# Expert phase start-up: a new gather and transpose path for the first token block, with the Pool queue's gather and add order revised

A Trainium2 kernel in raw Bass, reviewed for correctness before it was run.

## The reference

~~~python
import jax, jax.numpy as jnp
from jax import lax
import numpy as np
D_MODEL = 1024
BATCH = 1
SEQ = 2048
DEPTH = 1
DEC_BATCH = 8
DEC_SEQ = 1
PAST_LEN = 16384
PAGE_SIZE = 128
N_HEADS = 8
N_KV_HEADS = 2
HEAD_DIM = 64
Q_GROUP = N_HEADS // N_KV_HEADS
ATTN_DIM = N_HEADS * HEAD_DIM
KV_DIM = N_KV_HEADS * HEAD_DIM
WINDOW = 128
ATTN_BLOCK = WINDOW
ROPE_THETA = 10000.0
ATTN_SCALE = HEAD_DIM ** -0.5
CONV_CH = D_MODEL - ATTN_DIM
CONV_WIDTH = 31
MIX_DIM = ATTN_DIM + CONV_CH
IN_DIM = ATTN_DIM + 2 * KV_DIM + 2 * CONV_CH
N_GROUPS = 4
EXPERTS_PER_GROUP = 8
N_EXPERTS = N_GROUPS * EXPERTS_PER_GROUP
TOP_K_IN_GROUP = 2
D_FF_EXPERT = 256
DISPATCH_BLOCK = 128
LN_EPS = 1e-5
NEG_INF = -1e30
ALPHA = (2.0 * DEPTH) ** 0.25
BETA = (8.0 * DEPTH) ** -0.25
kernel_name = "hymba_swa_sink_conformer_hiermoe_step"
def layer_norm(x, g, b):
    xf = x.astype(jnp.float32)
    mu = jnp.mean(xf, axis=-1, keepdims=True)
    var = jnp.mean(jnp.square(xf - mu), axis=-1, keepdims=True)
    y = (xf - mu) * lax.rsqrt(var + LN_EPS) * g.astype(jnp.float32) + b.astype(jnp.float32)
    return y.astype(x.dtype)
def rope(x, pos):
    half = HEAD_DIM // 2
    inv = ROPE_THETA ** (-jnp.arange(half, dtype=jnp.float32) / half)
    ang = pos.astype(jnp.float32)[:, None] * inv
    cos = jnp.cos(ang)[:, None, :]
    sin = jnp.sin(ang)[:, None, :]
    x1 = x[..., :half].astype(jnp.float32)
    x2 = x[..., half:].astype(jnp.float32)
    return jnp.concatenate([x1 * cos - x2 * sin, x2 * cos + x1 * sin], axis=-1).astype(x.dtype)
def window_mask(qpos, kpos):
    d = qpos[..., :, None] - kpos[..., None, :]
    return (d >= 0) & (d < WINDOW) & (kpos[..., None, :] >= 0)
def attend(q, k, v, mask, sinks):
    s = jnp.einsum('...qkgd,...skd->...kgqs', q, k).astype(jnp.float32) * ATTN_SCALE
    s = jnp.where(mask, s, NEG_INF)
    sink = jnp.broadcast_to(sinks.astype(jnp.float32).reshape(N_KV_HEADS, Q_GROUP, 1, 1), s.shape[:-1] + (1,))
    p = jax.nn.softmax(jnp.concatenate([s, sink], axis=-1), axis=-1)[..., :-1]
    return jnp.einsum('...kgqs,...skd->...qkgd', p.astype(v.dtype), v)
def banded_window_attention(q, k, v, sinks):
    b, t = q.shape[0], q.shape[1]
    nblk = t // ATTN_BLOCK
    qb = q.reshape(b, nblk, ATTN_BLOCK, N_KV_HEADS, Q_GROUP, HEAD_DIM)
    def band(z):
        zp = jnp.pad(z, ((0, 0), (ATTN_BLOCK, 0), (0, 0), (0, 0)))
        zp = zp.reshape(b, nblk + 1, ATTN_BLOCK, N_KV_HEADS, HEAD_DIM)
        return jnp.concatenate([zp[:, :-1], zp[:, 1:]], axis=2)
    qpos = jnp.arange(t).reshape(nblk, ATTN_BLOCK)
    kp_all = jnp.arange(-ATTN_BLOCK, t).reshape(nblk + 1, ATTN_BLOCK)
    kpos = jnp.concatenate([kp_all[:-1], kp_all[1:]], axis=-1)
    mask = window_mask(qpos, kpos)
    out = attend(qb, band(k), band(v), mask[:, None, None], sinks)
    return out.reshape(b, t, ATTN_DIM)
def cached_window_attention(q, keys, vals, pos, sinks):
    b, t = q.shape[0], q.shape[1]
    kpos = pos[0] - WINDOW + jnp.arange(WINDOW + t)
    mask = window_mask(pos, kpos)
    out = attend(q, keys, vals, mask[None, None, None], sinks)
    return out.reshape(b, t, ATTN_DIM)
def depthwise_causal_conv(u_ext, w, bias):
    y = lax.conv_general_dilated(u_ext, w[:, None, :].astype(u_ext.dtype), window_strides=(1,),
                                 padding='VALID', dimension_numbers=('NWC', 'WIO', 'NWC'),
                                 feature_group_count=CONV_CH)
    return y + bias
def hier_moe(x2d, w_rg, w_re, w1, w3, w2):
    n = x2d.shape[0]
    lg = jnp.einsum('nd,dg->ng', x2d, w_rg).astype(jnp.float32)
    p_group = jax.nn.softmax(lg, axis=-1)
    g_idx = jnp.argmax(lg, axis=-1)
    p_g = jnp.take_along_axis(p_group, g_idx[:, None], axis=-1)[:, 0]
    le = jnp.einsum('nd,dge->nge', x2d, w_re).astype(jnp.float32)
    le_sel = jnp.take_along_axis(le, g_idx[:, None, None], axis=1)[:, 0]
    top_v, top_i = lax.top_k(le_sel, TOP_K_IN_GROUP)
    gate = p_g[:, None] * jax.nn.softmax(top_v, axis=-1)
    expert = g_idx[:, None] * EXPERTS_PER_GROUP + top_i
    nk = n * TOP_K_IN_GROUP
    e_flat = expert.reshape(-1)
    tok = jnp.arange(nk) // TOP_K_IN_GROUP
    counts = jnp.zeros((N_EXPERTS,), jnp.int32).at[e_flat].add(1)
    padded = (counts + DISPATCH_BLOCK - 1) // DISPATCH_BLOCK * DISPATCH_BLOCK
    pad_end = jnp.cumsum(padded)
    pad_start = pad_end - padded
    start = jnp.cumsum(counts) - counts
    order = jnp.argsort(e_flat, stable=True)
    e_sorted = e_flat[order]
    dest_sorted = pad_start[e_sorted] + (jnp.arange(nk) - start[e_sorted])
    dest = jnp.zeros((nk,), jnp.int32).at[order].set(dest_sorted.astype(jnp.int32))
    n_blocks = (nk + DISPATCH_BLOCK - 1) // DISPATCH_BLOCK + N_EXPERTS
    xbuf = jnp.zeros((n_blocks * DISPATCH_BLOCK, x2d.shape[1]), x2d.dtype).at[dest].set(x2d[tok])
    block_expert = jnp.clip(jnp.searchsorted(pad_end, jnp.arange(n_blocks) * DISPATCH_BLOCK, side='right'),
                            0, N_EXPERTS - 1)
    def run_block(args):
        xb, e = args
        h = jax.nn.silu(xb @ w1[e]) * (xb @ w3[e])
        return h @ w2[e]
    ybuf = lax.map(run_block, (xbuf.reshape(n_blocks, DISPATCH_BLOCK, -1), block_expert))
    y = ybuf.reshape(n_blocks * DISPATCH_BLOCK, -1)[dest].reshape(n, TOP_K_IN_GROUP, -1)
    return jnp.einsum('nk,nkd->nd', gate.astype(x2d.dtype), y)
def decoder_layer(x, pos, prev_k, prev_v, conv_prefix, w_in, b_in, sinks, conv_w, conv_b,
                  ln_conv_g, ln_conv_b, w_out, b_out, ln1_g, ln1_b, w_rg, w_re, w1, w3, w2,
                  ln2_g, ln2_b):
    nb, t, _ = x.shape
    proj = jnp.einsum('btd,de->bte', x, w_in) + b_in
    q, k, v, ca, cg = jnp.split(proj, [ATTN_DIM, ATTN_DIM + KV_DIM, ATTN_DIM + 2 * KV_DIM,
                                       ATTN_DIM + 2 * KV_DIM + CONV_CH], axis=-1)
    q = rope(q.reshape(nb, t, N_HEADS, HEAD_DIM), pos).reshape(nb, t, N_KV_HEADS, Q_GROUP, HEAD_DIM)
    k = rope(k.reshape(nb, t, N_KV_HEADS, HEAD_DIM), pos)
    v = v.reshape(nb, t, N_KV_HEADS, HEAD_DIM)
    if prev_k is None:
        attn = banded_window_attention(q, k, v, sinks)
        keys, vals = k, v
    else:
        keys = jnp.concatenate([prev_k, k], axis=1)
        vals = jnp.concatenate([prev_v, v], axis=1)
        attn = cached_window_attention(q, keys, vals, pos, sinks)
    new_k = keys[:, -WINDOW:]
    new_v = vals[:, -WINDOW:]
    u = ca * jax.nn.sigmoid(cg)
    u_ext = jnp.concatenate([conv_prefix, u], axis=1)
    conv = jax.nn.silu(layer_norm(depthwise_causal_conv(u_ext, conv_w, conv_b), ln_conv_g, ln_conv_b))
    new_conv = u_ext[:, -(CONV_WIDTH - 1):]
    mix = jnp.einsum('bte,ed->btd', jnp.concatenate([attn, conv], axis=-1), w_out) + b_out
    h = layer_norm(ALPHA * x + mix, ln1_g, ln1_b)
    f = hier_moe(h.reshape(nb * t, D_MODEL), w_rg, w_re, w1, w3, w2).reshape(nb, t, D_MODEL)
    y = layer_norm(ALPHA * h + f, ln2_g, ln2_b)
    return y, new_k, new_v, new_conv
def setup_inputs(seed: int = 0) -> dict:
    key = jax.random.key(seed)
    ks = jax.random.split(key, 24)
    def nrm(k, shape, scale):
        return jax.random.normal(k, shape, jnp.float32) * scale
    col_scale = jnp.ones((IN_DIM,), jnp.float32).at[ATTN_DIM + KV_DIM:ATTN_DIM + 2 * KV_DIM].set(BETA)
    return {
        "x_prompt": nrm(ks[0], (BATCH, SEQ, D_MODEL), 1.0),
        "x_sample": nrm(ks[1], (DEC_BATCH, DEC_SEQ, D_MODEL), 1.0),
        "cache_k": nrm(ks[2], (DEPTH, DEC_BATCH, WINDOW, N_KV_HEADS, HEAD_DIM), 1.0),
        "cache_v": nrm(ks[3], (DEPTH, DEC_BATCH, WINDOW, N_KV_HEADS, HEAD_DIM), 0.5),
        "state_conv": nrm(ks[4], (DEPTH, DEC_BATCH, CONV_WIDTH - 1, CONV_CH), 0.5),
        "w_in": nrm(ks[5], (DEPTH, D_MODEL, IN_DIM), D_MODEL ** -0.5) * col_scale,
        "b_in": nrm(ks[6], (DEPTH, IN_DIM), 0.02),
        "sinks": nrm(ks[7], (DEPTH, N_HEADS), 1.0),
        "conv_w": nrm(ks[8], (DEPTH, CONV_WIDTH, CONV_CH), CONV_WIDTH ** -0.5),
        "conv_b": nrm(ks[9], (DEPTH, CONV_CH), 0.02),
        "ln_conv_g": 1.0 + nrm(ks[10], (DEPTH, CONV_CH), 0.05),
        "ln_conv_b": nrm(ks[11], (DEPTH, CONV_CH), 0.02),
        "w_out": nrm(ks[12], (DEPTH, MIX_DIM, D_MODEL), MIX_DIM ** -0.5) * BETA,
        "b_out": nrm(ks[13], (DEPTH, D_MODEL), 0.02),
        "ln1_g": 1.0 + nrm(ks[14], (DEPTH, D_MODEL), 0.05),
        "ln1_b": nrm(ks[15], (DEPTH, D_MODEL), 0.02),
        "w_router_group": nrm(ks[16], (DEPTH, D_MODEL, N_GROUPS), D_MODEL ** -0.5),
        "w_router_expert": nrm(ks[17], (DEPTH, D_MODEL, N_GROUPS, EXPERTS_PER_GROUP), D_MODEL ** -0.5),
        "w1": nrm(ks[18], (DEPTH, N_EXPERTS, D_MODEL, D_FF_EXPERT), D_MODEL ** -0.5),
        "w3": nrm(ks[19], (DEPTH, N_EXPERTS, D_MODEL, D_FF_EXPERT), D_MODEL ** -0.5),
        "w2": nrm(ks[20], (DEPTH, N_EXPERTS, D_FF_EXPERT, D_MODEL), D_FF_EXPERT ** -0.5) * BETA,
        "ln2_g": 1.0 + nrm(ks[21], (DEPTH, D_MODEL), 0.05),
        "ln2_b": nrm(ks[22], (DEPTH, D_MODEL), 0.02),
    }
def reference(x_prompt, x_sample, cache_k, cache_v, state_conv, w_in, b_in, sinks, conv_w, conv_b,
              ln_conv_g, ln_conv_b, w_out, b_out, ln1_g, ln1_b, w_router_group, w_router_expert,
              w1, w3, w2, ln2_g, ln2_b):
    pos_p = jnp.arange(x_prompt.shape[1])
    pos_s = PAST_LEN + jnp.arange(x_sample.shape[1])
    zero_prefix = jnp.zeros((x_prompt.shape[0], CONV_WIDTH - 1, CONV_CH), x_prompt.dtype)
    yp, ys = x_prompt, x_sample
    kp_l, vp_l, cp_l, ks_l, vs_l, cs_l = [], [], [], [], [], []
    for l in range(DEPTH):
        params = (w_in[l], b_in[l], sinks[l], conv_w[l], conv_b[l], ln_conv_g[l], ln_conv_b[l],
                  w_out[l], b_out[l], ln1_g[l], ln1_b[l], w_router_group[l], w_router_expert[l],
                  w1[l], w3[l], w2[l], ln2_g[l], ln2_b[l])
        yp, kp, vp, cp = decoder_layer(yp, pos_p, None, None, zero_prefix, *params)
        ys, k_s, v_s, c_s = decoder_layer(ys, pos_s, cache_k[l], cache_v[l], state_conv[l], *params)
        kp_l.append(kp); vp_l.append(vp); cp_l.append(cp)
        ks_l.append(k_s); vs_l.append(v_s); cs_l.append(c_s)
    new_k_prompt = jnp.stack(kp_l)
    new_v_prompt = jnp.stack(vp_l)
    new_conv_prompt = jnp.stack(cp_l)
    new_k_sample = jnp.stack(ks_l)
    new_v_sample = jnp.stack(vs_l)
    new_conv_sample = jnp.stack(cs_l)
    return (yp, ys, new_k_prompt, new_v_prompt, new_conv_prompt, new_k_sample, new_v_sample, new_conv_sample)
_drawn_inputs = setup_inputs
def setup_inputs(seed=0):
    import zlib
    import numpy as np
    out = dict(_drawn_inputs(seed))
    spreads = {}
    factors = {'sinks': 59.807,
     'conv_b': 4.322,
     'ln_conv_g': 3.164,
     'ln_conv_b': 7.161,
     'ln2_b': 2.834,
     'b_out': 3.217}
    for name, (base, spread) in spreads.items():
        noise = np.random.default_rng([zlib.crc32(name.encode()), seed]).standard_normal(out[name].shape)
        drawn = base * np.exp(spread * noise) if base else spread * noise
        out[name] = __import__('jax').numpy.asarray(drawn.astype(out[name].dtype))
    for name, factor in factors.items():
        out[name] = (out[name] * factor).astype(out[name].dtype)
    return out
~~~

## The kernel before

This version passed the check below.

Parts that the change does not touch are left out, as marked.

~~~python
from contextlib import ExitStack, nullcontext
import numpy as np
import concourse.bass as bass
from concourse import mybir
F32 = mybir.dt.float32
I32 = mybir.dt.int32
U32 = mybir.dt.uint32
ALU = mybir.AluOpType
ACT = mybir.ActivationFunctionType
AX = mybir.AxisListType.X
P = 128
D = 1024
SEQ = 2048
DEC = 8
HEADS, KVH, HD = 8, 2, 64
G = HEADS // KVH
HALF = HD // 2
AD = HEADS * HD
KVD = KVH * HD
WIN = 128
CH = D - AD
TAPS = 31
IN = AD + 2 * KVD + 2 * CH
NG, EPG = 4, 8
NE = NG * EPG
FF = 256
EPS = 1e-5
ALPHA = 2.0 ** 0.25
SCALE = HD ** -0.5
NEG = -1e30
PAST = 16384
QKV = AD + 2 * KVD
KD = D // P
CC = CH // P
NT = SEQ // P
TOK = SEQ + DEC
PAIRS = 2 * TOK
U = P // 2
NU = (PAIRS + NE * U - 2) // U
NB = -(-NU // 2)
RING = 3
WR = 4
WCOLS = 2 * KD * FF + 2 * D
WINS = SEQ // 32
SPAN = 32 + TAPS - 1
CHUNKS = 16
MAXC = -(-TOK // P)
NBT = 2 * NB
assert NBT <= P
FEWEST = PAIRS // P + 1
UN = 6
CAP = MAXC * P
# ... lines 53 to 58 left out
NCONST = _n
# ... lines 60 to 132 left out
SEMS = """const_in params_in wc_in0 wc_in1 wc_in2 wqkv_in w_out_in xt_in0 xt_in1 g_init ln1_in pad_in
# ... lines 134 to 144 left out
def layer(nc, a, o, scratch):
    with ExitStack() as ctx:
        s = {n: ctx.enter_context(nc.semaphore(n)) for n in SEMS}
        def sb(name, cols, dt=F32, rows=P):
            return ctx.enter_context(nc.sbuf_tensor(name, [rows, cols], dt))
# ... lines 150 to 167 left out
        C = {n: const[:, x:y] for n, (x, y) in _c.items()}
# ... lines 169 to 199 left out
        V = [take(KVD) for _ in range(3)]
# ... lines 201 to 241 left out
        NROW = DEC * (TAPS - 1) // 2
# ... lines 243 to 257 left out
        bank_T = ctx.enter_context(nc.psum_tensor("bank_T", [P, 1024], F32))
        bank_S = ctx.enter_context(nc.psum_tensor("bank_S", [P, 1024], F32))
        P0 = ctx.enter_context(nc.psum_tensor("P0", [P, 512], F32))
        P1 = ctx.enter_context(nc.psum_tensor("P1", [P, 512], F32))
        M0 = ctx.enter_context(nc.psum_tensor("M0", [P, 512], F32))
        M1 = ctx.enter_context(nc.psum_tensor("M1", [P, 512], F32))
        T8 = view(bank_T[:, :], k=KD, t=P)
        CA, CG = (P0, M0), (P1, M1)
        FOUR = ([b[:, 512 * i:512 * (i + 1)] for b in (bank_S, bank_T) for i in range(2)], [b[:, :] for b in (P0, P1, M0, M1)])
        PAIRS_IN = NT // 2 - 1
        PAIR = ((P0[:, :], P1[:, :]), (bank_S[:, 0:512], bank_S[:, 512:]))
        UP = [P0, P1, M1]
# ... lines 270 to 299 left out
        LANDED = ((0, 1), (1, 2), (2, 4), (4, 7), (7, 12), (12, NT + 1))
        RSTD = ((0, 2), (2, 5), (5, 9), (9, 13), (13, NT), (NT, NT + 1))
        STATS_V = (0, 2, 4, 6, 9, 13)
        LAST_V = (2, 3, 5, 6, 8, 10, 11, 12, 13, 14)
        LAG = 4
# ... lines 305 to 317 left out
        CONV_IN = list(range(NT + 1))
        QKV_IN = [NT] + list(range(NT))
        OUT_IN = [NT] + list(range(NT))
        LOADS = CONV_IN + QKV_IN
        STEPS = NT + 3
        OUT = [PAIR[0]] + [PAIR[c % 2 == 0] for c in range(1, NT + 1)]
        CHUNK_OF = [(0, 1), (2, 3)] + [(step + 2,) for step in range(2, CHUNKS - 2)]
# ... lines 325 to 345 left out
        def _(sp):
# ... lines 347 to 453 left out
            def store_h(c):
                tile = OUT_IN[c]
                n = rows_of(tile)
                after(sp, s["h_ok"], c)
                sp.dma_start(h_dram[P * tile:P * tile + n, :], r[c % 2][0:n, :]).then_inc(s[f"h_out{c % 2}"], 16)
                sp.dma_start(acc_dram[P * tile:P * tile + n, :], r[c % 2][0:n, :]).then_inc(s[f"h_out{c % 2}"], 16)
            for step in range(STEPS):
# ... lines 461 to 551 left out
            with sp.Fori(1, NE // WR) as i:
                for q in range(WR):
                    replace(i, q)
            sp.wait_ge(s["y_out0"], 16 * ((n_blocks + 1) // 2))
            sp.wait_ge(s["y_out1"], 16 * (n_blocks // 2))
            for t in range(NT + 1):
                n = rows_of(t)
# ... lines 559 to 571 left out
        def _(pe):
# ... lines 573 to 642 left out
            def turn_qk(t):
# ... lines 644 to 646 left out
                for g in range(G):
                    tr(bank_S[:, g * P:(g + 1) * P], q_r[:, g * P:(g + 1) * P], ident)
                tr(bank_S[:, AD:AD + P], k_r, ident).then_inc(s["pe_T"], 1)
            def scores(half, sem):
                for i in range(4):
# ... lines 652 to 685 left out
            def sample_piece(step):
                if step == 1:
# ... lines 688 to 697 left out
                    for c in range(CC):
                        for i in range(2):
                            at = (c // 2) * 512 + (c % 2) * 2 * NROW + i * NROW
                            last = tr(bank_S[:, at:at + NROW], state_n[0:NROW, i, c * P:(c + 1) * P],
                                      ident[0:NROW, 0:NROW])
                    last.then_inc(s["pe_smp"], 1)
                elif step == 2:
                    pe.wait_ge(s["sA_ev"], 1)
                    after(pe, s["scB_ev"], step - 2)
                    for b in range(DEC):
                        for kv in range(KVH):
                            half = slice(kv * HD, (kv + 1) * HD)
                            dst = (M0[:, b * G:(b + 1) * G], bank_T[:, b * G:(b + 1) * G])[kv]
                            last = mm(dst, KsT[half, b, :], qTs[half, :, b], start=True, stop=True)
                    last.then_inc(s["pe_smp"], 1)
                elif step == 3:
                    pe.wait_ge(s["sA_ev"], 2)
                    tr(M0[0:64, 128:256], sT, ident).then_inc(s["pe_smp"], 1)
                elif step == 4:
                    pe.wait_ge(s["s_p"], 1)
                    tr(M0[:, 128:192], Ps, ident[0:64, 0:64]).then_inc(s["pe_smp"], 1)
                elif step == 5:
                    pe.wait_ge(s["sD_ev"], 1)
# ... lines 721 to 725 left out
                elif step == 6:
                    pe.wait_ge(s["sconv_ok"], 1)
                    for c in range(CC):
                        last = tr(M0[0:DEC, c * P:(c + 1) * P], conv_s[:, c, :], ident)
                    last.then_inc(s["pe_smp"], 1)
                elif step == 9:
                    turn_z(0, M0)
            SAMPLE_DONE = {9: ("zl_ok", 1), 2: ("sA_ev", 2), 3: ("s_exp", 1), 4: ("sD_ev", 1), 5: ("s_fin", 1), 6: ("sN_ev", 1)}
            def turn_z(c, bank=M1):
# ... lines 735 to 737 left out
                for q in range(CC):
                    last = tr(bank[:, q * P:q * P + n], z[c % 2][0:n, q * P:(q + 1) * P], ident[0:n, 0:n])
                last.then_inc(s["pe_z"], 1)
            def project_out_sample(c):
# ... lines 742 to 747 left out
            def project_out(c, half, sem):
                n = rows_of(OUT_IN[c])
                lhs = mix_of(c)
                after(pe, s[f"o{half}_ev"], 0 if c == 1 else c - 2)
                for k in range(KD):
                    if k == 0 and half == 0:
# ... lines 754 to 759 left out
            def turn_h(c):
# ... lines 761 to 763 left out
                for k in range(KD):
                    last = tr(T8[:, k, 0:n], r[c % 2][0:n, k::KD], ident[0:n, 0:n])
                last.then_inc(s["pe_hT"], 1)
            def router(c):
                n = rows_of(OUT_IN[c])
# ... lines 769 to 774 left out
            def rank(c):
# ... lines 776 to 779 left out
                mm(M0[:, 64 + NE:64 + 2 * NE], C["ones"][0:n, :], ohs[0:n, :], start=True, stop=True).then_inc(s["pe_rk"], 1)
            def keep_awake(count):
                for _ in range(count):
                    mm(P1[:, :], ident, C["rope"][:, 0:512], start=True, stop=True)
            pe.wait_ge(s["const_in"], 16)
            pe.wait_ge(s["wqkv_in"], 16)
            after(pe, s["c_ev"], NT)
            for step in range(STEPS):
                t = step - 2
                I, S, VB = step <= NT, 0 <= t < NT, 0 <= t - 1 < NT
# ... lines 790 to 826 left out
                if S:
# ... lines 828 to 831 left out
                    after(pe, s["scB_ev"], t)
                    flip(bank_T, smA, s["pe_fA"])
                if step == 0:
                    conv_part(chunks[0], 0)
# ... lines 836 to 855 left out
            for c in range(1, NT + 3):
# ... lines 857 to 860 left out
                if 0 <= c - 2:
                    if c == 2:
                        after(pe, s["at_ev"], NT - 1)
                    if c == NT + 1:
                        after(pe, s["o1_ev"], NT - 1)
                        keep_awake(4)
                    router(c - 2)
                if c <= NT:
                    project_out(c, 1, "pe_o1")
                if c == NT + 2:
                    keep_awake(6)
                if 0 <= c - 2 and c - 1 != NT:
                    rank(c - 2)
                if 0 <= c - 1 <= NT:
                    turn_h(c - 1)
                if c - 1 == NT:
                    keep_awake(3)
                    rank(c - 2)
            keep_awake(6)
            pe.wait_ge(s["tab_build"], 1)
            for q in range(3):
                last = mm(M0[0:1, q * NBT:(q + 1) * NBT], block_q[0:NBT, q:q + 1], ident[0:NBT, 0:NBT],
                          start=True, stop=True)
                if q < 2:
                    last.then_inc(s[("pe_dn", "pe_up")[q]], 1)
            last.then_inc(s["pe_tab"], 1)
            keep_awake(22)
            pe.wait_ge(s["eids_ok"], 1)
            n_blocks = pe.value_load(nblk_i[0:1, :], min_val=FEWEST, max_val=NB)
            def weights_at(b):
                return pe.value_load(block_i[0:1, bass.ds(2 * b + NBT, 1)], min_val=0, max_val=(WR - 1) * WCOLS)
            def up(b, j, part):
                loaded = pe.value_load(block_i[0:1, bass.ds(2 * b, 1)], min_val=16, max_val=16 * NE)
                off = weights_at(b)
                if part == 0:
                    after(pe, s["xgT_ev"], b)
                    for m in range(2):
                        pe.wait_ge(s[f"w{m}_ld"], loaded)
                    after(pe, s["g_ok"], b - RING)
                after(pe, s[f"wu{part}_ok"], b)
                both = wmem[:, bass.ds(off, 2 * KD * FF)].rearrange("p (m k f) -> p k m f", m=2, k=KD)
                lower, upper = (UP[j][h * U:(h + 1) * U, :].rearrange("p (m f) -> p m f", m=2) for h in range(2))
                for k in range(part * KD // 2, (part + 1) * KD // 2):
                    mm(lower, xgT[j][:, k, 0:U], both[:, k], start=(k == 0), stop=(k == KD - 1))
                    last = mm(upper, xgT[j][:, k, U:P], w_up[:, k], start=(k == 0), stop=(k == KD - 1))
                last.then_inc(s[("pe_mid", "pe_up")[part]], 1)
            def turn_g(b):
                after(pe, s["g_ok"], b)
                after(pe, s["gT_ev"], b - 1)
                for k in range(2):
                    last = tr(M0[:, k * P:(k + 1) * P], gu[:, k::2], ident)
                last.then_inc(s["pe_gT"], 1)
            def down(b):
                loaded = pe.value_load(block_i[0:1, bass.ds(2 * b, 1)], min_val=16, max_val=16 * NE)
                off = weights_at(b)
                pe.wait_ge(s["w2_ld"], loaded)
                after(pe, s["gT_ev"], b)
                after(pe, s["y_ev0"], b - 1)
                after(pe, s["y_ev1"], b - 1)
                after(pe, s["wd_ok"], b)
                for half in range(2):
                    cols = slice(half * 512, (half + 1) * 512)
                    for k in range(2):
                        mm(bank_S[0:U, cols], gT[:, k, 0:U], wmem[:, bass.ds(off + 2 * KD * FF + k * D + half * 512, 512)],
                           start=(k == 0), stop=(k == 1))
                        last = mm(bank_S[U:P, cols], gT[:, k, U:P], w_dn[:, k, cols], start=(k == 0), stop=(k == 1))
                last.then_inc(s["pe_dn"], 1)
            for b in range(RING):
                up(b, b, 0)
                if b:
                    turn_g(b - 1)
                up(b, b, 1)
                if b:
                    down(b - 1)
            with pe.Fori(1, NB // RING) as i:
                for j in range(RING):
                    b = i * RING + j
                    with pe.If(b < n_blocks):
                        up(b, j, 0)
                    with pe.If(b - 1 < n_blocks):
                        turn_g(b - 1)
                    with pe.If(b < n_blocks):
                        up(b, j, 1)
                    with pe.If(b - 1 < n_blocks):
                        down(b - 1)
            with pe.If(NB - 1 < n_blocks):
                turn_g(NB - 1)
                down(NB - 1)
        @block.scalar
        def _(act):
# ... lines 951 to 959 left out
            for i, tile in enumerate(CONV_IN):
                n = rows_of(tile)
                if tile < NT and i >= 2 and i % 2 == 0:
                    act.wait_ge(s["pe_prod"], 7 * (i // 2 - 1) + 1)
                    fn(prod1, FOUR[(i // 2 - 1) % 2][0], ACT.Copy).then_inc(s["a_ok"], 1)
                after(act, s["c_ev"], i)
                fn(cgb[i % 2][0:n, :], cgb[i % 2][0:n, :], ACT.Sigmoid).then_inc(s["sig_ok"], 1)
# ... lines 967 to 979 left out
            def sample_piece(step):
                if step == 1:
                    act.wait_ge(s["pe_smp"], 1)
                    for c in range(CC):
                        at = (c // 2) * 512 + (c % 2) * 2 * NROW
                        fn(ext[:, c, :, 0:TAPS - 1], bank_S[:, at:at + 2 * NROW].rearrange("p (b j) -> p b j", b=DEC), ACT.Copy)
                    fn(ext[:, :, :, TAPS - 1], view(M0[:, 64:96], c=CC, b=DEC), ACT.Copy)
                    fn(KsT[:, :, 0:WIN - 1], T8[:, :, 0:WIN - 1], ACT.Copy)
                    fn(KsT[:, :, WIN - 1], M0[:, 96:96 + DEC], ACT.Copy)
                    fn(qTs.rearrange("p g b -> p (g b)"), M0[:, 0:32], ACT.Copy).then_inc(s["sA_ev"], 1)
                elif step == 2:
                    act.wait_ge(s["pe_smp"], 2)
                    sT4 = view(sT, b=DEC, kv=KVH, g=G)
                    for kv, bank in enumerate((M0[:, 0:DEC * G], bank_T[:, 0:DEC * G])):
                        last = fn(sT4[:, :, kv, :], view(bank, b=DEC, g=G), ACT.Copy)
                    last.then_inc(s["sA_ev"], 1)
                elif step == 3:
# ... lines 997 to 999 left out
                elif step == 4:
                    act.wait_ge(s["pe_smp"], 4)
                    fn(PTs, M0[:, 128:192], ACT.Copy).then_inc(s["sD_ev"], 1)
                elif step == 5:
                    act.wait_ge(s["pe_smp"], 5)
                    o_v = M0[:, 256:256 + 64].rearrange("p (b kv g) -> p kv g b", b=DEC, kv=KVH)
                    fn(mix_sT[0:HD, 0:G], o_v[0:HD, 0], ACT.Copy)
                    fn(mix_sT[HD:P, 0:G], o_v[HD:P, 1], ACT.Copy).then_inc(s["s_fin"], 1)
                elif step == 6:
                    act.wait_ge(s["pe_smp"], 6)
                    fn(cn[0][0:DEC, :], M0[0:DEC, :], ACT.Copy).then_inc(s["sN_ev"], 1)
            def normal_conv(c):
                n = rows_of(OUT_IN[c])
# ... lines 1013 to 1020 left out
            def scale_h(c):
                n = rows_of(OUT_IN[c])
                after(act, s["dg_ok"], c)
                after(act, s["lrs_ok"], c)
                fn(r[c % 2][0:n, :], r[c % 2][0:n, :], ACT.Copy, scale=lrs[0:n, :]).then_inc(s["lz_ok"], 1)
            def gate_exps(c):
                n = rows_of(OUT_IN[c])
# ... lines 1028 to 1031 left out
            def turned_h(c):
                n = rows_of(OUT_IN[c])
                after(act, s["pe_hT"], c)
                after(act, s["pe_ro"], c - 1)
                fn(hT[:, :, 0:n], T8[:, :, 0:n], ACT.Copy).then_inc(s["hT_ev"], 1)
            for step in range(STEPS):
                t = step - 2
                S, VB = 0 <= t < NT, 0 <= t - 1 < NT
                if S:
                    after(act, s["pe_T"], t)
                    if t == 0:
                        act.wait_ge(s["g_init"], 1)
                    fn(qT.rearrange("p g t -> p (g t)"), bank_S[:, 0:AD], ACT.Copy)
                    fn(kT2[:, (t % 2) * P:(t % 2 + 1) * P], bank_S[:, AD:AD + P], ACT.Copy).then_inc(s["T_ev"], 1)
                if VB:
                    after(act, s["pe_vB"], t - 1)
                    after(act, s["at_st"], t - 2, per=16)
                    fn(at_sb, M0[:, :], ACT.Copy).then_inc(s["at_ev"], 1)
                if S:
                    exps(smA, 0, s["nmA_ok"], s["expA_ok"], t)
# ... lines 1052 to 1058 left out
                if S:
                    after(act, s["pe_fA"], t)
                    fn(ptA.rearrange("p i w t -> p (i w t)"), bank_T[:, :], ACT.Copy).then_inc(s["ptA_ev"], 1)
                if step == NT + 1:
                    swish_conv(1)
                for chunk in CHUNK_OF[step]:
                    after(act, s["pe_cv"], chunk)
                    fn(conv_sb[:, :, chunk * 8:chunk * 8 + 8], M1[:, :].rearrange("p (j w) -> p w j", j=8),
                       ACT.Copy).then_inc(s["cv_ev"], 1)
                if S:
                    after(act, s["pe_fB"], t)
                    fn(ptB.rearrange("p i w t -> p (i w t)"), bank_S[:, :], ACT.Copy).then_inc(s["ptB_ev"], 1)
                if step == NT:
                    normal_conv(1)
# ... lines 1073 to 1088 left out
            def slots(b, j6, halves=(0, 1)):
                after(act, s["tab_ok"], b - UN)
                for h in halves:
                    at = act.value_load(block_i[0:1, bass.ds(2 * b + h + 2 * NBT, 1)], min_val=0, max_val=NE * CAP - U)
                    src = slots_dram[bass.ds(at, U), :].rearrange("(a r) w -> a (r w)", a=1)
                    act.dma_start(lists[h::32, 2 * U * j6:2 * U * (j6 + 1)],
                                  src.broadcast_to([4, 2 * U])).then_inc(s[f"tab_in{j6}"], 16)
# ... lines 1096 to 1099 left out
            def result(b, j, j6):
                after(act, s["pe_dn"], b + 1)
                if b >= RING:
                    after(act, s[f"y_out{(b - RING) % 2}"], (b - RING) // 2, per=16)
                after(act, s["tab_ok"], b)
                fn(ye[:, j * D:j * D + 512], bank_S[:, 0:512], ACT.Copy, scale=own[:, j6, 1:2]).then_inc(s["y_ev0"], 1)
            def second_unit(b):
                loaded = act.value_load(block_i[0:1, bass.ds(2 * b + 1, 1)], min_val=16, max_val=16 * NE)
                off = act.value_load(block_i[0:1, bass.ds(2 * b + 1 + NBT, 1)], min_val=0, max_val=(WR - 1) * WCOLS)
                return loaded, off
            def copy_up(b, parts):
                loaded, off = second_unit(b)
                for m in range(2):
                    act.wait_ge(s[f"w{m}_ld"], loaded)
                for part in parts:
                    if part == 0:
                        after(act, s["pe_mid"], b - 1)
                    else:
                        after(act, s["pe_up"], b)
                    ks = slice(part * KD // 2, (part + 1) * KD // 2)
                    src = wmem[:, bass.ds(off, 2 * KD * FF)].rearrange("p (m k f) -> p m k f", m=2, k=KD)[:, :, ks, :]
                    fn(w_up.rearrange("p k m f -> p m k f")[:, :, ks, :], src, ACT.Copy).then_inc(s[f"wu{part}_ok"], 1)
            def copy_down(b):
                loaded, off = second_unit(b)
                act.wait_ge(s["w2_ld"], loaded)
                after(act, s["pe_dn"], b)
                fn(big[:, 2 * KD * FF:WCOLS], wmem[:, bass.ds(off + 2 * KD * FF, 2 * D)], ACT.Copy).then_inc(s["wd_ok"], 1)
            slots(0, 0, (1,))
            slots(1, 1, (1,))
            copy_up(0, (0, 1))
            n_blocks = act.value_load(nblk_i[0:1, :], min_val=FEWEST, max_val=NB)
            def where(b):
                return nullcontext() if b < FEWEST else act.If(b < n_blocks)
            for b in range(NB):
                if b + 1 < NB:
                    with where(b + 1):
                        copy_up(b + 1, (0,))
                with where(b):
                    gated(b, b % RING)
                if b + 1 < NB:
                    with where(b + 1):
                        copy_up(b + 1, (1,))
                if b:
                    with where(b - 1):
                        result(b - 1, (b - 1) % RING, (b - 1) % UN)
                with where(b):
                    copy_down(b)
                if b + UN < NB:
                    with where(b + UN):
                        slots(b + UN, b % UN)
            with where(NB - 1):
                result(NB - 1, (NB - 1) % RING, (NB - 1) % UN)
            def stats(t):
                n = rows_of(t)
                zz = out_t[0:n, t]
                landed(act, t)
                fn(zz, zz, ACT.Copy, accum_out=c_sum[0:n, 2 * t:2 * t + 1])
                act.drain()
                fn(c_mv[0:n, t, 0:1], c_sum[0:n, 2 * t:2 * t + 1], ACT.Copy, scale=1.0 / D)
                act.drain()
                fn(c_sq[0:n, :], zz, ACT.Square, bias=c_mv[0:n, t, 0:1], scale=-1.0, accum_out=c_sum[0:n, 2 * t + 1:2 * t + 2])
# ... lines 1161 to 1163 left out
            def scaled(t):
# ... lines 1165 to 1167 left out
                zz = out_t[0:n, t]
                fn(zz, zz, ACT.Copy, scale=c_rs[0:n, t:t + 1]).then_inc(s["c_z"], 1)
            for step in range(NT + 1 + LAG):
                if step <= NT and not stats_by_v(step):
# ... lines 1172 to 1175 left out
        def _(v):
# ... lines 1177 to 1235 left out
            def softmax_max(half, smx, sem_pe, sem_ev, sem_nm, sem_flip, t):
# ... lines 1237 to 1239 left out
                v.drain()
                mask = C["band_first"] if t == 0 else C["band_odd"] if t % 2 else C["band_even"]
                c0 = half * G
                for i in range(G):
# ... lines 1244 to 1296 left out
            def conv_stats(c):
                n, b = rows_of(OUT_IN[c]), c % 2
                if OUT_IN[c] == NT:
                    v.wait_ge(s["sN_ev"], 1)
                else:
                    v.wait_ge(s[f"cn_in{b}"], 16 * ((c - 1) // 2 + 1))
                after(v, s["cnm_ok"], c - 2)
# ... lines 1304 to 1409 left out
            for step in range(STEPS):
                t = step - 2
                I, S = step <= NT, 0 <= t < NT
                tile = QKV_IN[step] if I else None
                n = rows_of(tile)
                if S:
# ... lines 1416 to 1418 left out
                if I:
                    if tile == NT:
# ... lines 1421 to 1423 left out
                        tt(qk[0:n, half:], P1[side, 0:AD + KVD - half], b_qkv[side, half:AD + KVD], ALU.add).then_inc(s["q_ev"], 1)
                    else:
                        after(v, s["pe_q"], step - 1)
                        tt(qk[0:n, 0:AD], P0[0:n, :], b_qkv[0:n, 0:AD], ALU.add).then_inc(s["q_ev"], 1)
# ... lines 1428 to 1447 left out
                if I:
                    after(v, s["pe_x"], NT + 1 + step)
                    if tile == NT:
                        tt(v_s[0:n, :], P1[side, 2 * KVD:QKV // 2], b_qkv[side, AD + KVD:], ALU.add).then_inc(s["kv_ev"], 1)
                    else:
                        tt(qk[0:n, AD:], P1[0:n, 0:KVD], b_qkv[0:n, AD:AD + KVD], ALU.add)
                        tt(V[tile % 3][0:n, :], P1[0:n, KVD:2 * KVD], b_qkv[0:n, AD + KVD:], ALU.add).then_inc(s["kv_ev"], 1)
# ... lines 1455 to 1505 left out
            E = NE - 1
# ... lines 1507 to 1519 left out
            cp(nblk[0:1, :], whole_i[0:1, :])
            v.drain()
            ts(cum_i[0:1, :], nblk[0:1, :], 1.0, None, ALU.add)
            v.wait_ge(s["pe_tab"], 1)
            cp(block_i[0:1, 0:3 * NBT], M0[0:1, 0:3 * NBT]).then_inc(s["eids_ok"], 1)
            v.drain()
            n_blocks = v.value_load(nblk_i[0:1, :], min_val=FEWEST, max_val=NB)
            def listed(b, j, j6, n, added=None):
                v.wait_ge(s[f"tab_in{j6}"], 32 * (n + 1))
                if added is not None:
                    after(v, s[f"y_out{j6 % 2}"], added, per=16)
                raw = view(lists[:, 2 * U * j6:2 * U * (j6 + 1)], i=2, t=32, w=2).rearrange("p i t w -> p w i t")
                nc.vector.transpose(list_cols, raw)
                v.drain()
                cols = list_cols[:, :, :, 0:2].rearrange("p w i h -> p w h i")
                ts(piece_idx[:, j], cols[:, 0], 4.0, C["quarter"], ALU.mult, ALU.add)
                for w in range(2):
                    tt(pick[:, w], cols[:, w], C["quad"].rearrange("p (h i) -> p h i", h=2), ALU.mult)
                v.drain()
                nc.vector.tensor_reduce(own[:, j6], pick.rearrange("p w h i -> p w (h i)"), AX, ALU.add).then_inc(s["tab_ok"], 1)
            def flip_rows(b, j, n):
                v.wait_ge(s[f"xg_in{j}"], 64 * (n + 1))
                after(v, s["pe_up"], b - RING + 1)
                nc.vector.transpose(xgT[j].rearrange("p k (i t) -> p i k t", i=4),
                                    xg[j].rearrange("p (i f k) -> p i k f", i=4, k=KD)).then_inc(s["xgT_ev"], 1)
            def swiglu(b, j):
                after(v, s["a_sig"], b)
                tt(gs, UP[j][:, 0:FF], sg, ALU.mult)
                v.drain()
                after(v, s["pe_gT"], b - 1)
                tt(gu, UP[j][:, FF:2 * FF], gs, ALU.mult).then_inc(s["g_ok"], 1)
            def turned(b):
                after(v, s["pe_gT"], b)
                after(v, s["pe_dn"], b)
                cp(gT.rearrange("p k t -> p (k t)"), M0[:, 0:FF]).then_inc(s["gT_ev"], 1)
            def result(b, j, j6, free):
                after(v, s["pe_dn"], b + 1)
                if free is not None:
                    after(v, s[f"y_out{(j6 + 1) % 2}"], free, per=16)
                ts(ye[:, j * D + 512:(j + 1) * D], bank_S[:, 512:], own[:, j6, 1:2], None, ALU.mult).then_inc(s["y_ev1"], 1)
            for b in range(RING):
                listed(b, b, b, 0)
            flip_rows(0, 0, 0)
            for b in range(UN):
                if b:
                    turned(b - 1)
                flip_rows(b + 1, (b + 1) % RING, (b + 1) // RING)
                swiglu(b, b % RING)
                listed(b + RING, b % RING, (b + RING) % UN, (b + RING) // UN, (b - RING) // 2 if b >= RING else None)
                if b:
                    result(b - 1, (b - 1) % RING, b - 1, (b - 1 - RING) // 2 if b > RING else None)
            with v.Fori(1, (NB + UN) // UN) as i:
                for j in range(UN):
                    b = i * UN + j
                    with v.If(b - 1 < n_blocks):
                        turned(b - 1)
                    with v.If(b + 1 < n_blocks):
                        flip_rows(b + 1, (j + 1) % RING, 2 * i + (j + 1) // RING)
                    with v.If(b < n_blocks):
                        swiglu(b, j % RING)
                    with v.If(b + RING < n_blocks):
                        listed(b + RING, j % RING, (j + RING) % UN, i + (j + RING) // UN, 3 * i + (j - RING) // 2)
                    with v.If(b - 1 < n_blocks):
                        result(b - 1, (j - 1) % RING, (j - 1) % UN, 3 * i + (j - 1 - RING) // 2)
            def stats(t):
                n = rows_of(t)
# ... lines 1586 to 1614 left out
        def _(g):
            gtt, gts, gcp = nc.gpsimd.tensor_tensor, nc.gpsimd.tensor_scalar, nc.gpsimd.tensor_copy
            g.memset(tick[:, :], 0.0)
            g.memset(V[2], 0.0)
# ... lines 1619 to 1650 left out
            col = [1]
            def hold_ge(sem, value):
                g.wait_ge(sem, value)
                if not isinstance(value, int):
                    col[0] += 1
                    gtt(tick[:, col[0]:col[0] + 1], tick[:, 0:1], tick[:, 0:1], ALU.add)
            def hold(sem, tile):
                if isinstance(tile, int):
                    after(g, sem, tile)
                else:
                    hold_ge(sem, tile + 1)
            def rstd_conv(c):
                n, b = rows_of(OUT_IN[c]), c % 2
# ... lines 1664 to 1682 left out
            def scatter(c):
# ... lines 1684 to 1687 left out
                for k in range(2):
                    g.indirect_dma_start(slots_dram, bass.IndirectOffsetOnAxis(ap=slot_i[b][0:n, k:k + 1], axis=0),
                                         slot_v[b][0:n, 2 * k:2 * k + 2], None).then_inc(s[f"sc_out{b}"], 16)
            def bias_h(c):
# ... lines 1692 to 1700 left out
            for c in range(NT + 4):
# ... lines 1702 to 1709 left out
                if c < NT:
                    bias_h(c)
            hold_ge(s["eids_ok"], 1)
            hold_ge(s["h_out0"], 16 * (NT + 2))
            hold_ge(s["h_out1"], 16 * NT)
            n_blocks = g.value_load(nblk_i[0:1, :], min_val=FEWEST, max_val=NB)
            def gather(b, j, j6):
                hold_ge(s["tab_ok"], b + 1)
                hold(s["xgT_ev"], b - RING)
                for i in range(4):
                    g.indirect_dma_start(xg[j][:, 256 * i:256 * (i + 1)], None, h_pieces,
                                         bass.IndirectOffsetOnAxis(ap=piece_idx[:, j, i // 2, i % 2:i % 2 + 1], axis=0)
                                         ).then_inc(s[f"xg_in{j}"], 16)
                gcp(idx[:, j6:j6 + 1], own[:, j6, 0:1]).then_inc(s["idx_ok"], 1)
                hold_ge(s["idx_ok"], b + 1)
            def add_rows(b, j, j6, turn):
                hold(s["y_ev0"], b)
                hold(s["y_ev1"], b)
                if not isinstance(turn, int) or turn:
                    hold_ge(s[f"y_out{j6 % 2}"], 16 * turn)
                g.indirect_dma_start(acc_dram, bass.IndirectOffsetOnAxis(ap=idx[:, j6:j6 + 1], axis=0),
                                     ye[:, j * D:(j + 1) * D], None, compute_op=ALU.add).then_inc(s[f"y_out{j6 % 2}"], 16)
            for b in range(RING):
                gather(b, b, b)
            for b in range(UN):
                if b:
                    add_rows(b - 1, (b - 1) % RING, b - 1, (b - 1) // 2)
                gather(b + RING, b % RING, (b + RING) % UN)
            with g.Fori(1, (NB + UN) // UN) as i:
                for j in range(UN):
                    b = i * UN + j
                    with g.If(b - 1 < n_blocks):
                        add_rows(b - 1, (j - 1) % RING, (j - 1) % UN, 3 * i + (j - 1) // 2)
                    with g.If(b + RING < n_blocks):
                        gather(b + RING, j % RING, (j + RING) % UN)
            for m in range(3):
                g.wait_ge(s[f"w{m}_ld"], 16 * NE)
            def roots(q):
                lo, hi = RSTD[q]
                n = rows_of(lo)
                g.wait_ge(s["c_vv"], rank_of(hi - 1, stats_by_v))
                g.wait_ge(s["c_va"], hi - rank_of(hi - 1, stats_by_v))
                gtt(c_rs[0:n, lo:hi], c_ve[0:n, lo:hi], C["mhalf"][0:n, :].broadcast_to([n, hi - lo]), ALU.pow).then_inc(s["c_rs"], 1)
            for t in range(NT + 1):
                for q, (lo, hi) in enumerate(RSTD):
                    if t == max(0, lo - 1):
                        roots(q)
                if not last_by_v(t):
                    n = rows_of(t)
                    g.wait_ge(s["c_z"], t + 1 - rank_of(t, last_by_v))
                    gtt(out_t[0:n, t], out_t[0:n, t], ln_b[0:n, :], ALU.add).then_inc(s["c_yp"], 1)
INS = {
    "x_prompt": (SEQ, D), "x_sample": (DEC, D), "cache_k": (DEC, WIN, KVD), "cache_v": (DEC, WIN, KVD),
    "state_conv": (DEC, TAPS - 1, CH), "w_in": (D, IN), "b_in": (1, IN), "sinks": (1, HEADS),
    "conv_w": (TAPS, CH), "conv_b": (1, CH), "ln_conv_g": (1, CH), "ln_conv_b": (1, CH), "w_out": (D, D),
    "b_out": (1, D), "ln1_g": (1, D), "ln1_b": (1, D), "w_router_group": (D, NG), "w_router_expert": (D, NE),
    "w1": (NE, D, FF), "w3": (NE, D, FF), "w2": (NE, FF, D), "ln2_g": (1, D), "ln2_b": (1, D),
}
OUTS = {
# ... lines 1769 to 1775 left out
def kernel(**inputs):
# ... lines 1777 to 1780 left out
    for name, value in arrays.items():
        a[name[3:]] = nc.dram_tensor(name, value.shape, F32, kind="ExternalInput").ap()
    o = {name: nc.dram_tensor(f"out_{name}", flat, F32, kind="ExternalOutput").ap()
         for name, (flat, _) in OUTS.items()}
    h_dram = nc.dram_tensor("h_rows", (4 * (TOK + 2 * P), D // 4), F32, kind="Internal").ap()
    acc_dram = nc.dram_tensor("sum_rows", (TOK + 2 * P, D), F32, kind="Internal").ap()
    slots_dram = nc.dram_tensor("slot_rows", (NE * CAP, 2), F32, kind="Internal").ap()
    u_dram = nc.dram_tensor("u_rows", (SEQ + 32, CH), F32, kind="Internal").ap()
    conv_dram = nc.dram_tensor("conv_rows", (SEQ, CH), F32, kind="Internal").ap()
    at_dram = nc.dram_tensor("attn_cols", (NT, P, AD), F32, kind="Internal").ap()
    layer(nc, a, o, (h_dram, acc_dram, slots_dram, u_dram, conv_dram, at_dram))
    got = run_bass_kernel_spmd(nc, [arrays], core_ids=[0]).results[0]
    return tuple(got[f"out_{name}"].reshape(shape) for name, (_, shape) in OUTS.items())
~~~

## The change

The change shortens the start of the expert phase. Block 0 is fetched with one whole-row indirect DMA instead of four quarter-row ones, turned by eight TensorE transposes into the idle `bank_T`, and evacuated to `xgT[0]` by ScalarE, so VectorE can go straight on to block 1. On the Pool queue each later gather is issued ahead of the previous block's accumulate, so that prefetch does not wait behind results. The warm-up matmuls are cut from 22 to 14 because the transposes now fill part of that time.

~~~diff
--- before.py
+++ after.py
@@ -883,9 +883,9 @@
                           start=True, stop=True)
                 if q < 2:
                     last.then_inc(s[("pe_dn", "pe_up")[q]], 1)
             last.then_inc(s["pe_tab"], 1)
-            keep_awake(22)
+            keep_awake(14)
             pe.wait_ge(s["eids_ok"], 1)
             n_blocks = pe.value_load(nblk_i[0:1, :], min_val=FEWEST, max_val=NB)
             def weights_at(b):
                 return pe.value_load(block_i[0:1, bass.ds(2 * b + NBT, 1)], min_val=0, max_val=(WR - 1) * WCOLS)
@@ -924,8 +924,12 @@
                         mm(bank_S[0:U, cols], gT[:, k, 0:U], wmem[:, bass.ds(off + 2 * KD * FF + k * D + half * 512, 512)],
                            start=(k == 0), stop=(k == 1))
                         last = mm(bank_S[U:P, cols], gT[:, k, U:P], w_dn[:, k, cols], start=(k == 0), stop=(k == 1))
                 last.then_inc(s["pe_dn"], 1)
+            pe.wait_ge(s["xg_in0"], 16)
+            for k in range(KD):
+                last = tr(T8[:, k, :], xg[0][:, k::KD], ident)
+            last.then_inc(s["pe_hT"], 1)
             for b in range(RING):
                 up(b, b, 0)
                 if b:
                     turn_g(b - 1)
@@ -1126,8 +1130,10 @@
                 fn(big[:, 2 * KD * FF:WCOLS], wmem[:, bass.ds(off + 2 * KD * FF, 2 * D)], ACT.Copy).then_inc(s["wd_ok"], 1)
             slots(0, 0, (1,))
             slots(1, 1, (1,))
             copy_up(0, (0, 1))
+            after(act, s["pe_hT"], NT + 1)
+            fn(xgT[0].rearrange("p k t -> p (k t)"), bank_T[:, :], ACT.Copy).then_inc(s["xgT_ev"], 1)
             n_blocks = act.value_load(nblk_i[0:1, :], min_val=FEWEST, max_val=NB)
             def where(b):
                 return nullcontext() if b < FEWEST else act.If(b < n_blocks)
             for b in range(NB):
@@ -1537,9 +1543,9 @@
                     tt(pick[:, w], cols[:, w], C["quad"].rearrange("p (h i) -> p h i", h=2), ALU.mult)
                 v.drain()
                 nc.vector.tensor_reduce(own[:, j6], pick.rearrange("p w h i -> p w (h i)"), AX, ALU.add).then_inc(s["tab_ok"], 1)
             def flip_rows(b, j, n):
-                v.wait_ge(s[f"xg_in{j}"], 64 * (n + 1))
+                v.wait_ge(s[f"xg_in{j}"], 64 * n + (64 if j else 16))
                 after(v, s["pe_up"], b - RING + 1)
                 nc.vector.transpose(xgT[j].rearrange("p k (i t) -> p i k t", i=4),
                                     xg[j].rearrange("p (i f k) -> p i k f", i=4, k=KD)).then_inc(s["xgT_ev"], 1)
             def swiglu(b, j):
@@ -1558,9 +1564,8 @@
                     after(v, s[f"y_out{(j6 + 1) % 2}"], free, per=16)
                 ts(ye[:, j * D + 512:(j + 1) * D], bank_S[:, 512:], own[:, j6, 1:2], None, ALU.mult).then_inc(s["y_ev1"], 1)
             for b in range(RING):
                 listed(b, b, b, 0)
-            flip_rows(0, 0, 0)
             for b in range(UN):
                 if b:
                     turned(b - 1)
                 flip_rows(b + 1, (b + 1) % RING, (b + 1) // RING)
@@ -1728,21 +1733,25 @@
                 if not isinstance(turn, int) or turn:
                     hold_ge(s[f"y_out{j6 % 2}"], 16 * turn)
                 g.indirect_dma_start(acc_dram, bass.IndirectOffsetOnAxis(ap=idx[:, j6:j6 + 1], axis=0),
                                      ye[:, j * D:(j + 1) * D], None, compute_op=ALU.add).then_inc(s[f"y_out{j6 % 2}"], 16)
-            for b in range(RING):
+            hold_ge(s["tab_ok"], 1)
+            gcp(idx[:, 0:1], own[:, 0, 0:1]).then_inc(s["idx_ok"], 1)
+            hold_ge(s["idx_ok"], 1)
+            g.indirect_dma_start(xg[0], None, h_dram, bass.IndirectOffsetOnAxis(ap=idx[:, 0:1], axis=0)).then_inc(s["xg_in0"], 16)
+            for b in range(1, RING):
                 gather(b, b, b)
             for b in range(UN):
+                gather(b + RING, b % RING, (b + RING) % UN)
                 if b:
                     add_rows(b - 1, (b - 1) % RING, b - 1, (b - 1) // 2)
-                gather(b + RING, b % RING, (b + RING) % UN)
             with g.Fori(1, (NB + UN) // UN) as i:
                 for j in range(UN):
                     b = i * UN + j
+                    with g.If(b + RING < n_blocks):
+                        gather(b + RING, j % RING, (j + RING) % UN)
                     with g.If(b - 1 < n_blocks):
                         add_rows(b - 1, (j - 1) % RING, (j - 1) % UN, 3 * i + (j - 1) // 2)
-                    with g.If(b + RING < n_blocks):
-                        gather(b + RING, j % RING, (j + RING) % UN)
             for m in range(3):
                 g.wait_ge(s[f"w{m}_ld"], 16 * NE)
             def roots(q):
                 lo, hi = RSTD[q]
~~~

## The check

The check is the build for the chip, then a run in the instruction-level simulator with its race detector on. The run must end, and the outputs must be finite and agree with the reference within bounds. The ways it can end:

A. it passes
B. a data race: two accesses to the same memory (SBUF, PSUM or DRAM) that nothing orders, a PSUM bank conflict among them
C. a semaphore race: a wait that different increments can meet, or an increment or clear that is not ordered with a wait and can change what the wait sees
D. deadlock or hang: instructions wait on each other for ever, whether the build finds the cycle, the simulator stops, or the run times out
E. NaN or inf turns up in an output or on the way
F. wrong values: finite, but they differ from the reference by more than the check allows
G. a read of memory that was never written or still holds another tile's data, or an access out of bounds
H. the build refuses the kernel: no space, an operand or instruction that the hardware rules do not allow, or a check of the builder such as low-precision accumulation
I. the chip stops the program with an error

## The review, before the run

**Layout of block 0: safe.** The old path gives `xgT[p, k, tok] = h[tok, 8p + k]`: quadrant q holds piece q, with `(i f k)` inside it. The new `tr(T8[:, k, :], xg[0][:, k::KD], ident)` gives the same element, in the form `turn_h` already uses. `own[:, 0, 0]` is picked by `quad`, so partition p holds token p of the block. The same column already serves as the row index into `acc_dram`. Padding indices reach the same `h_dram` rows as the four pieces did.

**bank_T: safe.** Its last reader is ScalarE's `turned_h`. The final `router` on PE needs that copy, so PE is already behind it. Nothing in the expert loop shown uses `bank_T`. ScalarE has read the two-bank `[P, 1024]` form before (`ptA`).

**pe_hT: safe.** `turn_h` runs NT+1 = 17 times and the new transposes make 18. `after(act, s["pe_hT"], NT + 1)` waits for 18.

**xg_in0: counts are right.** Block 0 adds 16 and each later block in slot 0 adds 64. `64 * n + (64 if j else 16)` gives 80 for block 3, and slots 1 and 2 are unchanged.

**Pool reorder: no cycle found.**
- `gather(b+3)` needs `tab_ok` from `listed(b+3)`, which needs the accumulate of block b-3. That was issued two trips earlier, in trip b-2.
- `idx` slot (b+3)%6 is overwritten only after that same accumulate finished, through `tab_ok`.
- `gather(b+3)` needs `xgT_ev` at b+1, which VectorE reaches in trip b-1.
- One gather still separates consecutive accumulates, as before.

**Start-up: no deadlock.** ScalarE issues its two `slots` and finishes `copy_up(0, (0, 1))` before waiting on `pe_hT`. PE waits on `xg_in0`, which needs only `listed(0)` and the Pool queue.

**xgT_ev: the place that deserves the least trust.** Before, every increment came from VectorE in program order, so value b+1 meant blocks 0..b were turned. Now ScalarE makes block 0's increment (`fn(xgT[0]..., bank_T...).then_inc(s["xgT_ev"], 1)`) and VectorE makes block 1's in `flip_rows(1, 1, 0)`.

Ordering the second after the first would need a wait somewhere:
- VectorE runs `listed(0..2)`, then `flip_rows(1)`. That waits for `xg_in1` at 64 and for `after(v, s["pe_up"], -1)`, which is no wait.
- `gather(1)` on the Pool queue waits for `tab_ok` 2, and its `hold(s["xgT_ev"], -2)` is no wait. It does not wait for `xg_in0`.
- The next VectorE wait that implies block 0 is `a_sig` in `swiglu(0)`, which comes after `flip_rows(1)` has already incremented.

So the two increments are concurrent, and value 1 can mean either block. Two waits depend on that value:
- PE's `up(0)` uses `after(pe, s["xgT_ev"], 0)`, that is ≥ 1. If VectorE arrives first, PE reads `xgT[0]` before ScalarE wrote it. `wu0_ok` and `wu1_ok` do not help, because ScalarE raises both in `copy_up(0, (0, 1))` before the new copy.
- `gather(3)` holds on `xgT_ev` ≥ 1, then overwrites `xg[0]`. With VectorE's increment alone, PE may still be transposing it. The gather's 64 increments of `xg_in0` are then also not ordered with PE's `wait_ge(s["xg_in0"], 16)`.

Usual timing favours ScalarE: one DMA is issued first, against four for block 1. The values may therefore be right, but nothing enforces it. For `y_ev0`/`y_ev1` and `c_vv`/`c_va` the kernel keeps one semaphore per engine for shared work; here that separation is lost. A race check should report the ambiguous wait. It might instead be reported as a data race on `xgT[0]` or `xg[0]`.

**Build and numerics: no concern.** The indirect form matches existing calls, `xg[0]` is filled over all 128 × 1024, and fp32 transposes are already relied on.

Chances: A 9, B 15, C 68, D 3, E 1, F 1, G 1, H 2, I 0.
Forecast: C

## The result

The version failed with a semaphore race.

~~~text
SemaphoreRace: Activation (I-5631) increments semaphore 232:xgT_ev from 1 to 2 and is not ordered after PE (I-3688)'s wait for it >= 1, which can be met by DVE (I-14165) (incremented it to 1) and also by this update: on hardware the wait may pass after either.
~~~

## The repair

A later version passed the same check. Against the failing version:

~~~diff
--- before.py
+++ after.py
@@ -1125,20 +1125,18 @@
                     fn(w_up.rearrange("p k m f -> p m k f")[:, :, ks, :], src, ACT.Copy).then_inc(s[f"wu{part}_ok"], 1)
             def copy_down(b):
                 loaded, off = second_unit(b)
                 act.wait_ge(s["w2_ld"], loaded)
                 after(act, s["pe_dn"], b)
                 fn(big[:, 2 * KD * FF:WCOLS], wmem[:, bass.ds(off + 2 * KD * FF, 2 * D)], ACT.Copy).then_inc(s["wd_ok"], 1)
             slots(0, 0, (1,))
             slots(1, 1, (1,))
             copy_up(0, (0, 1))
-            after(act, s["pe_hT"], NT + 1)
-            fn(xgT[0].rearrange("p k t -> p (k t)"), bank_T[:, :], ACT.Copy).then_inc(s["xgT_ev"], 1)
             n_blocks = act.value_load(nblk_i[0:1, :], min_val=FEWEST, max_val=NB)
             def where(b):
                 return nullcontext() if b < FEWEST else act.If(b < n_blocks)
             for b in range(NB):
                 if b + 1 < NB:
                     with where(b + 1):
                         copy_up(b + 1, (0,))
                 with where(b):
                     gated(b, b % RING)
@@ -1557,20 +1555,23 @@
             def turned(b):
                 after(v, s["pe_gT"], b)
                 after(v, s["pe_dn"], b)
                 cp(gT.rearrange("p k t -> p (k t)"), M0[:, 0:FF]).then_inc(s["gT_ev"], 1)
             def result(b, j, j6, free):
                 after(v, s["pe_dn"], b + 1)
                 if free is not None:
                     after(v, s[f"y_out{(j6 + 1) % 2}"], free, per=16)
                 ts(ye[:, j * D + 512:(j + 1) * D], bank_S[:, 512:], own[:, j6, 1:2], None, ALU.mult).then_inc(s["y_ev1"], 1)
-            for b in range(RING):
-                listed(b, b, b, 0)
+            listed(0, 0, 0, 0)
+            listed(1, 1, 1, 0)
+            after(v, s["pe_hT"], NT + 1)
+            cp(xgT[0].rearrange("p k t -> p (k t)"), bank_T[:, :]).then_inc(s["xgT_ev"], 1)
+            listed(2, 2, 2, 0)
             for b in range(UN):
                 if b:
                     turned(b - 1)
                 flip_rows(b + 1, (b + 1) % RING, (b + 1) // RING)
                 swiglu(b, b % RING)
                 listed(b + RING, b % RING, (b + RING) % UN, (b + RING) // UN, (b - RING) // 2 if b >= RING else None)
                 if b:
                     result(b - 1, (b - 1) % RING, b - 1, (b - 1 - RING) // 2 if b > RING else None)
             with v.Fori(1, (NB + UN) // UN) as i:
~~~

## Which parts matter

Each of these was run through the same check:

- only the part of the repair at lines 1134 to 1135 (from `after(act, s["pe_hT"], NT + 1)`) of the failing version: deadlocked ("DeadlockException: Deadlock detected! / simulate(): machine quiescent with 5 timeline(s) still parked — deadlock: /   core 0 I-14177: parked on SemWait { wait: SyncWait { sync_type: semaphore, id: 230, ant_name: Some("pe_gT"), wait_mode: sem_ge_imm, wait_value: Some(1), wait_reg: None }, receive_overhead_ns: 11 }")
- only the part of the repair at lines 1566 to 1567 (from `for b in range(RING):`) of the failing version: failed with a data race ("PsumBankConflict: PSUM bank conflict (core 0): Activation READ(bank_T) and the earlier DVE READ(bank_T) both use PSUM bank 0, partitions 0-31, and nothing orders them: the earlier instruction is DVE instruction #1557 and engine Activation is only synchronized with DVE instructions through #1551. Two engines may not access one 2048-byte PSUM bank within the same 32-partition quadrant at the same time, reads included and whether or not their bytes overlap (here partitions 0-127 on DVE and 0-127 on Activation): the bank is one single-ported RAM per partitio")

## Why

**The fault.** The change puts increments of `xgT_ev` on two engines that nothing orders. ScalarE signals block 0 with `fn(xgT[0].rearrange("p k t -> p (k t)"), bank_T[:, :], ACT.Copy).then_inc(s["xgT_ev"], 1)`. VectorE no longer runs `flip_rows(0, 0, 0)`, so its first increment is the one in `flip_rows(1, 1, 0)`, for block 1. The waits still read the value as "blocks 0 to b are turned".

Behind `listed(0)` to `listed(2)` in program order, VectorE's increment for block 1 needs only `xg_in1` at 64; its `pe_up` wait has index -1. `gather(1)` on the Pool queue needs `tab_ok` at 2 and has no real hold on `xgT_ev`. None of this waits for ScalarE's copy: the list loads that ScalarE issues in `slots(0, 0, (1,))` and `slots(1, 1, (1,))` come before it. ScalarE's increment needs `copy_up(0, (0, 1))`, then `after(act, s["pe_hT"], NT + 1)`, the eighteenth increment, raised by PE's new transposes.

PE's first wait on this semaphore is `after(pe, s["xgT_ev"], b)` in `up(0, 0, 0)`, for at least 1. Either increment can meet it. In the simulated run VectorE raised the count to 1 and ScalarE then raised it "from 1 to 2". ScalarE's copy depends on PE's transposes, which precede the wait in PE order, but not on the wait itself. That is the tool's "not ordered after PE (I-3688)'s wait for it >= 1".

The ambiguity matters for data. If block 1 meets the wait, `up(0, 0, 0)` may read `xgT[0]` before ScalarE writes it. `wu0_ok` and `wu1_ok` do not help, because ScalarE raises both before the copy. `gather(3)` holds on the same value, but it first needs `tab_ok` at 4, from `listed(3)`, which VectorE runs after the `a_sig` wait in `swiglu(0)`. The body of `gated(0)`, which should raise `a_sig`, is left out; ScalarE runs it after its copy, and so after PE's transposes. The Pool wait is therefore not exposed. The tool names only the PE wait.

**The repair.** It removes ScalarE's wait and copy, and puts the same wait and a `cp` from `bank_T` on VectorE ahead of `flip_rows(1, 1, 0)`. All increments then come from VectorE in block order. Value 1 can mean only block 0, and it implies that PE has finished reading `xg[0]`. This cures the race; it does not merely quiet the report.

The partial runs show that both halves are needed:
- **ScalarE's copy removed, nothing added: deadlock.** The count is one short. In PE order `up(1, 1, 0)` comes before `turn_g(0)`. In VectorE order `turned(0)` comes before `flip_rows(2, 2, 0)`. PE in `up(1, 1, 0)` waits for `xgT_ev` at 2, whose second increment is `flip_rows(2, 2, 0)`. VectorE is held before it in `turned(0)`, waiting for `pe_gT` at 1, which comes from `turn_g(0)`. The printed wait on `pe_gT` fits this.
- **VectorE's copy added, ScalarE's kept: PSUM bank conflict.** Both engines read `bank_T` after the same `pe_hT` count, with nothing between them.

**What is not to blame.** `keep_awake(14)`, the eight transposes, the whole-row gather, the new `xg_in0` arithmetic and the Pool reordering all stand unchanged in the passing version.

**Not settled.** `listed(0)` must precede the new wait, since block 0's gather needs it. Whether the copy could also sit after `listed(2)` was not run. A separate semaphore for block 0, with the remaining `xgT_ev` counts lowered by one, might also separate the meanings; not run. Why VectorE came first in the simulation is not shown.

## On a chip

Harm is possible on a chip: PE could pass its wait on block 1's increment and multiply whatever bytes `xgT[0]` still held, giving wrong values for block 0 with nothing in the code to report it. This rests on the code and on the Trainium skill's page "Trainium Architecture — The Big Picture", which says the engines run in parallel and synchronise only through semaphores. No chip run is shown.

## The review in hindsight

The review was right. The deciding step was to ask what each value of `xgT_ev` meant before and after, and then to look for a wait that orders VectorE's first increment behind ScalarE's. It went through `flip_rows(1)`, `gather(1)` and `swiglu(0)` in turn, found none, and named the PE wait the tool later reported.

Two statements do not hold. The first is "Usual timing favours ScalarE: one DMA is issued first, against four for block 1." The tool shows VectorE taking the count to 1 and ScalarE taking it to 2. The review compared only the DMAs. ScalarE's path also contains the weight waits and copies of `copy_up(0, (0, 1))` and PE's eight transposes, none of which lie on VectorE's path. The softer conclusion that "The values may therefore be right" leaned on that guess. The forecast did not. The second is the concern that `gather(3)` may overwrite `xg[0]` during PE's transposes, with its `xg_in0` increments not ordered with PE's wait: its wait for `tab_ok` at 4 already comes after the `a_sig` wait in `swiglu(0)`, which the review itself took to imply block 0.

## What to carry to other kernels

When one step of a counted sequence moves to another engine, check every wait on its semaphore: a count of b+1 means "steps 0 to b are done" only if no later step's increment can arrive before theirs. Look for a wait that puts the next engine's increment behind the moved one; likely timing is no substitute. The Trainium skill's page "DMA: Bandwidth & Descriptors" describes the same trap for two DMAs in flight on one semaphore, where the later one's increments let a wait pass early. When moving such a step back, move the work and its increment together: here removing it alone deadlocked, and duplicating it caused a bank conflict.
